# Ordering of the shared `stage` and `side` tiles around the Vector engine's residual adds and block transposes

A Trainium2 kernel in raw Bass, reviewed for correctness before it was run.

## The reference

~~~python
import math
import jax, jax.numpy as jnp
from jax import lax
import numpy as np
D_MODEL = 2048
BATCH = 1
SEQ = 256
DEPTH = 1
N_MIXERS = 3
EPS = 1e-6
PLE_DIM = 256
D_FF = -(-8 * D_MODEL // (3 * 256)) * 256
SB_HEAD_DIM = 128
SB_HEADS = D_MODEL // SB_HEAD_DIM
Q_BLOCK = 128
S5_GROUP = 16
S5_GROUPS = D_MODEL // S5_GROUP
S5_STATE = 64
S5_CHUNK = 128
ML_HEADS = 8
ML_QK_DIM = D_MODEL // ML_HEADS // 2
ML_V_DIM = D_MODEL // ML_HEADS
ML_NQK = ML_HEADS * ML_QK_DIM
ML_IN = 2 * ML_NQK + 2 * D_MODEL + 2 * ML_HEADS
ML_CHUNK = 128
N_SB = (DEPTH + 2) // N_MIXERS
N_S5 = (DEPTH + 1) // N_MIXERS
N_ML = DEPTH // N_MIXERS
kernel_name = "hybrid_sb_s5_mlstm_trunk"
def rms_norm(x, g):
    xf = x.astype(jnp.float32)
    y = xf * lax.rsqrt(jnp.mean(xf * xf, axis=-1, keepdims=True) + EPS)
    return (y * g.astype(jnp.float32)).astype(x.dtype)
def split_heads(t, n, d):
    b, l, _ = t.shape
    return t.reshape(b, l, n, d).transpose(0, 2, 1, 3)
def stick_breaking_attention(h, w_in, q_gain, k_gain, w_out):
    bsz, seq, _ = h.shape
    q, k, v = jnp.split(h @ w_in, 3, axis=-1)
    q = rms_norm(split_heads(q, SB_HEADS, SB_HEAD_DIM), q_gain).astype(jnp.float32)
    k = rms_norm(split_heads(k, SB_HEADS, SB_HEAD_DIM), k_gain).astype(jnp.float32)
    v = split_heads(v, SB_HEADS, SB_HEAD_DIM).astype(jnp.float32)
    q = q * (SB_HEAD_DIM ** -0.5)
    nb = seq // Q_BLOCK
    q_blocks = q.reshape(bsz, SB_HEADS, nb, Q_BLOCK, SB_HEAD_DIM).transpose(2, 0, 1, 3, 4)
    key_pos = jnp.arange(seq)
    def block(args):
        qb, b = args
        z = jnp.einsum('bhqd,bhkd->bhqk', qb, k)
        q_pos = b * Q_BLOCK + jnp.arange(Q_BLOCK)
        strict = key_pos[None, :] < q_pos[:, None]
        log_1m = jnp.where(strict, jax.nn.log_sigmoid(-z), 0.0)
        rest = lax.cumsum(log_1m, axis=3, reverse=True) - log_1m
        a = jnp.where(strict, jnp.exp(jax.nn.log_sigmoid(z) + rest), 0.0)
        return jnp.einsum('bhqk,bhkd->bhqd', a, v)
    o = lax.map(block, (q_blocks, jnp.arange(nb)))
    o = o.transpose(1, 0, 3, 2, 4).reshape(bsz, seq, D_MODEL).astype(h.dtype)
    return o @ w_out
def s5_layer(h, w_in, lam_re, lam_im, log_dt, b_re, b_im, c_re, c_im, d_skip, w_glu, w_out):
    bsz, seq, _ = h.shape
    f32 = jnp.float32
    u = (h @ w_in).astype(f32).reshape(bsz, seq, S5_GROUPS, S5_GROUP)
    dt = jnp.exp(log_dt.astype(f32))[:, None]
    lr, li = lam_re.astype(f32), lam_im.astype(f32)
    mag = jnp.exp(lr * dt)
    ar, ai = mag * jnp.cos(li * dt), mag * jnp.sin(li * dt)
    den = lr * lr + li * li
    cr = ((ar - 1.0) * lr + ai * li) / den
    ci = (ai * lr - (ar - 1.0) * li) / den
    br, bi = b_re.astype(f32), b_im.astype(f32)
    bbr = cr[..., None] * br - ci[..., None] * bi
    bbi = cr[..., None] * bi + ci[..., None] * br
    cre, cim, dsk = c_re.astype(f32), c_im.astype(f32), d_skip.astype(f32)
    nc = seq // S5_CHUNK
    u_c = u.reshape(bsz, nc, S5_CHUNK, S5_GROUPS, S5_GROUP).transpose(1, 2, 0, 3, 4)
    a_r = jnp.broadcast_to(ar, (S5_CHUNK, bsz, S5_GROUPS, S5_STATE))
    a_i = jnp.broadcast_to(ai, (S5_CHUNK, bsz, S5_GROUPS, S5_STATE))
    def combine(e1, e2):
        a1r, a1i, x1r, x1i = e1
        a2r, a2i, x2r, x2i = e2
        return (a2r * a1r - a2i * a1i, a2r * a1i + a2i * a1r,
                a2r * x1r - a2i * x1i + x2r, a2r * x1i + a2i * x1r + x2i)
    def chunk_step(carry, uc):
        sr, si = carry
        bur = jnp.einsum('gpc,tbgc->tbgp', bbr, uc)
        bui = jnp.einsum('gpc,tbgc->tbgp', bbi, uc)
        pr, pi, xr, xi = lax.associative_scan(combine, (a_r, a_i, bur, bui), axis=0)
        xr = xr + pr * sr - pi * si
        xi = xi + pr * si + pi * sr
        y = (jnp.einsum('gcp,tbgp->tbgc', cre, xr) - jnp.einsum('gcp,tbgp->tbgc', cim, xi)
             + dsk * uc)
        return (xr[-1], xi[-1]), y
    init = (jnp.zeros((bsz, S5_GROUPS, S5_STATE), f32), jnp.zeros((bsz, S5_GROUPS, S5_STATE), f32))
    _, y = lax.scan(chunk_step, init, u_c)
    y = y.transpose(2, 0, 1, 3, 4).reshape(bsz, seq, D_MODEL).astype(h.dtype)
    g = jax.nn.gelu(y)
    g = g * jax.nn.sigmoid(g @ w_glu)
    return g @ w_out
def mlstm_layer(h, w_in, gate_bias, head_gain, w_out):
    bsz, seq, _ = h.shape
    f32 = jnp.float32
    proj = h @ w_in
    q, k, v, o, gi = jnp.split(proj, [ML_NQK, 2 * ML_NQK, 2 * ML_NQK + D_MODEL, 2 * ML_NQK + 2 * D_MODEL], axis=-1)
    q = split_heads(q, ML_HEADS, ML_QK_DIM).astype(f32)
    k = split_heads(k, ML_HEADS, ML_QK_DIM).astype(f32) * (ML_QK_DIM ** -0.5)
    v = split_heads(v, ML_HEADS, ML_V_DIM).astype(f32)
    gates = gi.astype(f32) + gate_bias.astype(f32)
    i_pre = gates[..., :ML_HEADS].transpose(0, 2, 1)
    log_f = jax.nn.log_sigmoid(gates[..., ML_HEADS:]).transpose(0, 2, 1)
    nc = seq // ML_CHUNK
    def to_chunks(t):
        t = t.reshape(bsz, ML_HEADS, nc, ML_CHUNK, *t.shape[3:])
        return jnp.moveaxis(t, 2, 0)
    causal = jnp.tril(jnp.ones((ML_CHUNK, ML_CHUNK), dtype=bool))
    def step(carry, xs):
        c_st, n_st, m_st = carry
        qc, kc, vc, ic, fc = xs
        bcum = jnp.cumsum(fc, axis=-1)
        dmat = jnp.where(causal, bcum[..., :, None] - bcum[..., None, :] + ic[..., None, :], -jnp.inf)
        inter = bcum + m_st[..., None]
        m_row = jnp.maximum(jnp.max(dmat, axis=-1), inter)
        w = jnp.exp(dmat - m_row[..., None])
        w_inter = jnp.exp(inter - m_row)
        s = jnp.einsum('bhtd,bhsd->bhts', qc, kc) * w
        num = (jnp.einsum('bhts,bhsv->bhtv', s, vc)
               + w_inter[..., None] * jnp.einsum('bhtd,bhdv->bhtv', qc, c_st))
        den = jnp.sum(s, axis=-1) + w_inter * jnp.einsum('bhtd,bhd->bht', qc, n_st)
        h_t = num / jnp.maximum(jnp.abs(den), jnp.exp(-m_row))[..., None]
        b_last = bcum[..., -1]
        dec = b_last[..., None] - bcum + ic
        m_new = jnp.maximum(b_last + m_st, jnp.max(dec, axis=-1))
        wk = jnp.exp(dec - m_new[..., None])
        carry_scale = jnp.exp(b_last + m_st - m_new)
        c_new = carry_scale[..., None, None] * c_st + jnp.einsum('bhsd,bhsv->bhdv', kc * wk[..., None], vc)
        n_new = carry_scale[..., None] * n_st + jnp.einsum('bhs,bhsd->bhd', wk, kc)
        return (c_new, n_new, m_new), h_t
    init = (jnp.zeros((bsz, ML_HEADS, ML_QK_DIM, ML_V_DIM), f32),
            jnp.zeros((bsz, ML_HEADS, ML_QK_DIM), f32),
            jnp.zeros((bsz, ML_HEADS), f32))
    _, hs = lax.scan(step, init, (to_chunks(q), to_chunks(k), to_chunks(v), to_chunks(i_pre), to_chunks(log_f)))
    hs = jnp.moveaxis(hs, 0, 2).reshape(bsz, ML_HEADS, seq, ML_V_DIM).transpose(0, 2, 1, 3)
    hs = rms_norm(hs, head_gain).reshape(bsz, seq, D_MODEL).astype(h.dtype)
    hs = jax.nn.sigmoid(o) * hs
    return hs @ w_out
def swiglu(h, w_gate, w_up, w_down):
    return (jax.nn.silu(h @ w_gate) * (h @ w_up)) @ w_down
def setup_inputs(seed: int = 0) -> dict:
    key = jax.random.key(seed)
    ks = iter(jax.random.split(key, 40))
    def nrm(shape, scale):
        return jax.random.normal(next(ks), shape, jnp.float32) * scale
    D = D_MODEL
    G, P, GS = S5_GROUPS, S5_STATE, S5_GROUP
    n_idx = jnp.arange(P, dtype=jnp.float32)
    f_bias = jnp.linspace(3.0, 6.0, ML_HEADS, dtype=jnp.float32)
    return {
        "x": nrm((BATCH, SEQ, D), 1.0),
        "p": nrm((DEPTH, BATCH, SEQ, PLE_DIM), 1.0),
        "norm_mix": 1.0 + nrm((DEPTH, D), 0.02),
        "norm_ffn": 1.0 + nrm((DEPTH, D), 0.02),
        "sb_w_in": nrm((N_SB, D, 3 * D), D ** -0.5),
        "sb_q_gain": 1.0 + nrm((N_SB, SB_HEAD_DIM), 0.02),
        "sb_k_gain": 1.0 + nrm((N_SB, SB_HEAD_DIM), 0.02),
        "sb_w_out": nrm((N_SB, D, D), D ** -0.5),
        "s5_w_in": nrm((N_S5, D, D), D ** -0.5),
        "s5_lam_re": -0.5 * jnp.exp(nrm((N_S5, G, P), 0.05)),
        "s5_lam_im": math.pi * n_idx + nrm((N_S5, G, P), 0.05),
        "s5_log_dt": jax.random.uniform(next(ks), (N_S5, G), jnp.float32, math.log(1e-3), math.log(1e-1)),
        "s5_b_re": nrm((N_S5, G, P, GS), (2 * GS) ** -0.5),
        "s5_b_im": nrm((N_S5, G, P, GS), (2 * GS) ** -0.5),
        "s5_c_re": nrm((N_S5, G, GS, P), (2 * P) ** -0.5),
        "s5_c_im": nrm((N_S5, G, GS, P), (2 * P) ** -0.5),
        "s5_d": nrm((N_S5, G, GS), 1.0),
        "s5_w_glu": nrm((N_S5, D, D), D ** -0.5),
        "s5_w_out": nrm((N_S5, D, D), D ** -0.5),
        "ml_w_in": nrm((N_ML, D, ML_IN), D ** -0.5),
        "ml_gate_bias": jnp.concatenate([jnp.zeros((ML_HEADS,), jnp.float32), f_bias])[None, :] + nrm((N_ML, 2 * ML_HEADS), 0.1),
        "ml_head_gain": 1.0 + nrm((N_ML, ML_HEADS, ML_V_DIM), 0.02),
        "ml_w_out": nrm((N_ML, D, D), D ** -0.5),
        "ffn_w_gate": nrm((DEPTH, D, D_FF), D ** -0.5),
        "ffn_w_up": nrm((DEPTH, D, D_FF), D ** -0.5),
        "ffn_w_down": nrm((DEPTH, D_FF, D), D_FF ** -0.5),
        "ple_norm": 1.0 + nrm((DEPTH, D), 0.02),
        "ple_w_gate": nrm((DEPTH, D, D), D ** -0.5),
        "ple_w_proj": nrm((DEPTH, PLE_DIM, D), PLE_DIM ** -0.5),
    }
def reference(x, p, norm_mix, norm_ffn, sb_w_in, sb_q_gain, sb_k_gain, sb_w_out,
              s5_w_in, s5_lam_re, s5_lam_im, s5_log_dt, s5_b_re, s5_b_im, s5_c_re, s5_c_im,
              s5_d, s5_w_glu, s5_w_out, ml_w_in, ml_gate_bias, ml_head_gain, ml_w_out,
              ffn_w_gate, ffn_w_up, ffn_w_down, ple_norm, ple_w_gate, ple_w_proj):
    for i in range(DEPTH):
        kind, j = i % N_MIXERS, i // N_MIXERS
        hn = rms_norm(x, norm_mix[i])
        if kind == 0:
            y = stick_breaking_attention(hn, sb_w_in[j], sb_q_gain[j], sb_k_gain[j], sb_w_out[j])
        elif kind == 1:
            y = s5_layer(hn, s5_w_in[j], s5_lam_re[j], s5_lam_im[j], s5_log_dt[j], s5_b_re[j], s5_b_im[j],
                         s5_c_re[j], s5_c_im[j], s5_d[j], s5_w_glu[j], s5_w_out[j])
        else:
            y = mlstm_layer(hn, ml_w_in[j], ml_gate_bias[j], ml_head_gain[j], ml_w_out[j])
        x = x + y
        x = x + swiglu(rms_norm(x, norm_ffn[i]), ffn_w_gate[i], ffn_w_up[i], ffn_w_down[i])
        gate = jax.nn.sigmoid(rms_norm(x, ple_norm[i]) @ ple_w_gate[i])
        x = x + gate * (p[i] @ ple_w_proj[i])
    return x
_drawn_inputs = setup_inputs
def setup_inputs(seed=0):
    import zlib
    import numpy as np
    out = dict(_drawn_inputs(seed))
    spreads = {}
    factors = {'norm_mix': 4.145, 'norm_ffn': 4.869, 'sb_q_gain': 8.0, 'sb_k_gain': 8.0, 'ple_norm': 8.0}
    for name, (base, spread) in spreads.items():
        noise = np.random.default_rng([zlib.crc32(name.encode()), seed]).standard_normal(out[name].shape)
        drawn = base * np.exp(spread * noise) if base else spread * noise
        out[name] = __import__('jax').numpy.asarray(drawn.astype(out[name].dtype))
    for name, factor in factors.items():
        out[name] = (out[name] * factor).astype(out[name].dtype)
    return out
~~~

## The kernel before

This version failed with a data race:

~~~text
RaceCondition: Single-core race (core 0)
WRITE(stage) without proper synchronization with prior op READ(stage) which is DVE instruction #317, but this WRITE is only synchronized with DVE instructions through #316.
Prior Instruction I-3176 : DVE StreamTranspose wait:S[acc_free01]>=9 out=[dt.float32@side_set:[[1024, 32], [128, 2], [256, 4], [1, 32]]] in=[dt.float32@stage_set:[[1024, 32], [128, 8], [1, 32]]] 
Current Instruction I-3204 : DVE TensorTensor wait:S[half_done]>=14 out=[dt.float32@stage_set:[[1024, 128], [1, 512]]] in=[dt.float32@acc10_set:[[512, 128], [1, 512]], dt.float32@x_set+512:[[4096, 128], [1, 512]]] op=AluOpType.add  update:S[acc_free10]++1
~~~

Parts that the change does not touch are left out, as marked.

~~~python
import itertools
from contextlib import ExitStack
import numpy as np
import concourse.bass as bass
from concourse import mybir
F32 = mybir.dt.float32
F32R = mybir.dt.float32r
ACT = mybir.ActivationFunctionType
ALU = mybir.AluOpType
AX_X = mybir.AxisListType.X
P = 128
NT = 512
WARM = 4, 9
RING = 4
EPS = 1e-6
ROW = 512
MASKED = -1e30
def trunk(nc, x_in, p_in, g_mix, g_ffn, w_in, g_q, g_k, w_o, w_gate, w_up, w_down, g_ple, w_pg, w_pp, out):
    _, SEQ, D = x_in.shape
    TB = SEQ // P
    KD = D // P
    FF = w_gate.shape[1]
    KF = FF // P
    KP = w_pp.shape[0] // P
    HD = g_q.shape[1]
    HEADS = D // HD
    HG = NT // HD
    GROUPS = HEADS // HG
    XN = D // NT
    FN = FF // NT
    CB = NT // P
    assert TB == 2 and HD == P and D % NT == 0 and FF % NT == 0 and KP == 2 and KD == 16 and HG == 4
    D_UNITS = [[2 * i, 2 * i + 1] for i in range(KD // 2)]
    F_UNITS = ([[2 * i, 2 * i + 1] for i in range(6)] + [[c] for c in range(12, 16)]
               + [[2 * i, 2 * i + 1] for i in range(8, KF // 2)])
    G_UNITS = [[2 * i, 2 * i + 1] for i in range(5)] + [[c] for c in range(10, KD)]
    DU, FU, EU = len(D_UNITS), len(F_UNITS), len(G_UNITS) + 1
    AU = 3 * DU
    CU = 2 * DU
    B_HEAD = [(t, D_UNITS[u]) for t in range(2) for u in range(6)] + [(t, D_UNITS[u]) for t in range(2) for u in (6, 7)]
    BH = len(B_HEAD)
    B_END = [B_HEAD.index((t, D_UNITS[7])) for t in range(2)]
    assert all(n % RING == 0 for n in (AU, CU, FU, EU, BH, DU))
    A0 = 0
    B0 = A0 + GROUPS * AU
    B2 = B0 + BH
    C0 = B2 + (XN - 2) * DU
    D0 = C0 + FN * CU
    E0 = D0 + XN * FU
    TA, TBO = 0, 3 * GROUPS
    TC = TBO + XN
    TD = TC + 2 * FN
    TE = TD + XN
# ... lines 54 to 58 left out
    X_ROUNDS = KD // 2 + 1
    B_LEFT = [(0, B_P0 + 1), (1, B_P1 + 1), (0, B_P0 + 2), (1, B_P1 + 2)]
    SETS0 = X_ROUNDS + 4 * GROUPS
    SETS0_T0, SETS0_T1 = (X_ROUNDS + 1) // 2 + 4 * GROUPS, X_ROUNDS // 2
    C_SET, E_SET = 0, 1
    LAST = XN - 1
    F_TURN, H_TURN, P_TURN = 0, LAST, LAST + FN
    A_EVERY, B_EVERY = 3, 2
    R_AT, W_AT = 3, 6
    Q = 32
    QN = P // Q
    QUADRANTS = list(itertools.product(range(QN), range(QN)))
    TURN_AT, TURN_UNITS = 2, 5
    TURN_HI, TURN_LO = TURN_AT + TURN_UNITS + 1, TURN_AT + TURN_UNITS + 2
    B_ADD, B_TURN, B_UNITS, B_HI, B_LO = (0, 5, 11), (1, 7, 13), 4, (5, 11, 17), (6, 12, 18)
    with ExitStack() as ctx:
        def sb(name, shape, dt=F32, where=ctx):
            return where.enter_context(nc.sbuf_tensor(name, shape, dt, align_bytes=32))
        def row(name, shape, dt=F32, where=ctx):
            return where.enter_context(nc.sbuf_tensor(name, shape, dt, align_bytes=ROW))
        def sem(name):
            return ctx.enter_context(nc.semaphore(name))
# ... lines 81 to 90 left out
        MIX, FFN, PLE, QG, KG = 0, KD, 2 * KD, 3 * KD, 3 * KD + 1
# ... lines 92 to 128 left out
        acc = [[ctx.enter_context(nc.psum_tensor(f"acc{i}{tb}", [P, NT], F32)) for tb in range(TB)] for i in range(2)]
        Z = ctx.enter_context(nc.psum_tensor("Z", [P, NT], F32))
        R = ctx.enter_context(nc.psum_tensor("R", [P, NT], F32))
        T = [ctx.enter_context(nc.psum_tensor(f"T{i}", [P, 2, SEQ], F32)) for i in range(2)]
        O = T[1]
# ... lines 134 to 150 left out
        turned_hi = sem("turned_hi")
        side_ready = sem("side_ready")
        side_hi_ready = sem("side_hi_ready")
        side_lo_ready = sem("side_lo_ready")
# ... lines 155 to 179 left out
        out_done = sem("out_done")
        def left(eng, pair, tiles):
            for tb in range(TB):
                eng.wait_ge(acc_free[pair][tb], tiles)
        def rounds_of_set(k):
            return SETS0_T0 + k + 1, SETS0_T1 + k + 1
# ... lines 186 to 189 left out
        def _(sp):
# ... lines 191 to 220 left out
            for u, (t, blocks) in enumerate(B_HEAD):
                load(B0 + u, u, blocks, w_o[:, t * NT:(t + 1) * NT])
            with nc.Fori(0, XN - 2, engines=[mybir.EngineType.SP], hint_back_edge=True) as n:
                for u in range(DU):
                    load(B2 + n * DU + u, u, D_UNITS[u], w_o[:, 2 * NT:][:, bass.ts(n, NT)])
            with nc.Fori(0, FN, engines=[mybir.EngineType.SP], hint_back_edge=True) as j:
                for part, w in enumerate((w_gate, w_up)):
                    for u in range(DU):
                        load(C0 + j * CU + part * DU + u, u, D_UNITS[u], w[:, bass.ts(j, NT)])
            with nc.Fori(0, XN, engines=[mybir.EngineType.SP], hint_back_edge=True) as n:
                for u in range(FU):
                    load(D0 + n * FU + u, u, F_UNITS[u], w_down[:, bass.ts(n, NT)])
            with nc.Fori(0, XN, engines=[mybir.EngineType.SP], hint_back_edge=True) as n:
                for u, blocks in enumerate(G_UNITS):
                    load(E0 + n * EU + u, u, blocks, w_pg[:, bass.ts(n, NT)])
                load(E0 + n * EU + EU - 1, EU - 1, list(range(KP)), w_pp[:, bass.ts(n, NT)])
        @block.gpsimd
        def _(pool):
            HALF_MS = TB * HG
# ... lines 240 to 263 left out
            NORM_STEPS = 8
            HEAD_STEPS = 9
# ... lines 266 to 275 left out
            def head_norm(n, scale, step, pair_before, tiles_before):
# ... lines 277 to 287 left out
                for tb in range(TB):
# ... lines 289 to 291 left out
                    last.then_inc(pool_step if tb == 0 else head_scale_ready, 1)
            def store_x(t, pair, tiles):
                left(pool, pair, tiles)
                pool.tensor_copy(x[:, :, bass.ts(t, NT)], stage[:, :, :]).then_inc(x_stored, 1)
            norm(0, 0)
# ... lines 297 to 302 left out
            for t in range(XN):
                store_x(t, *B_LEFT[t])
            norm(1, heads_end)
            with nc.Fori(0, XN, engines=[mybir.EngineType.Pool], hint_back_edge=True) as t:
# ... lines 307 to 309 left out
        def _(act):
# ... lines 311 to 332 left out
            def side_hi(k, t, gain):
                act.wait_ge(side_ready, k + 1)
                for i in range(CB):
                    c = t * CB + i
                    last = act.activation(xT[0][:, bass.ds(c, 1), :].rearrange("p a s -> p (a s)"), side[:, i, :], ACT.Copy,
                                          scale=gains[:, bass.ds(gain + c, 1)])
                last.then_inc(side_hi_ready, 1)
            def square_tile(t, pair, tiles, done):
                left(act, pair, tiles)
                for tb in range(TB):
                    act.wait_ge(x_ssq_ready, done * TB + tb)
                    act.activation(junk[:, :], stage[:, tb, :], ACT.Square,
                                   accum_out=x_ssq[:, bass.ds(t, 1), tb:tb + 1].rearrange("p a b -> p (a b)")).then_inc(x_ssq_ready, 1)
            def square_heads(U, tile, n, pair):
                act.wait_ge(head_ssq_ready, n)
                act.wait_ge(half_done, tile + 1)
                act.activation(squares[:, 0, :], acc[pair][0][:, :], ACT.Square)
                act.wait_ge(unit_used, U + 1)
                act.activation(squares[:, 1, :], acc[pair][1][:, :], ACT.Square).then_inc(squares_ready, 1)
            def turn_heads(to, gain, r, pair_of_heads):
                act.wait_ge(T_ready, X_ROUNDS + r + 1)
# ... lines 354 to 413 left out
            for u, (t, blocks) in enumerate(B_HEAD):
                hi(B0 + u, u, len(blocks))
                if u == 1:
                    keep_v(GROUPS - 1, B0 - 1)
                attend(u, GROUPS - 1, B_EVERY)
            for u in range(2 * DU):
                hi(B2 + u, u, 2)
                for t in range(LAST):
                    if u == B_ADD[t] + 1:
                        square_tile(t, *B_LEFT[t], XN + t)
                    if u == B_HI[t]:
                        side_hi(F_TURN + t, t, FFN)
            def hidden_hi(j):
                act.wait_ge(side_ready, H_TURN + j + 1)
                act.activation(hT[0][:, bass.ds(j * CB, CB), :], side[:, :, :], ACT.Copy).then_inc(side_hi_ready, 1)
            def gate_up(j, first=False):
                U0 = C0 + j * CU
                for u in range(CU):
                    hi(U0 + u, u, 2)
                    for t in range(LAST):
                        if first and u == B_HI[t] - 2 * DU:
                            side_hi(F_TURN + t, t, FFN)
                    if first and u == 3:
                        square_tile(LAST, *B_LEFT[LAST], 2 * XN - 1)
                    if first and u == 5:
                        turn_tile(LAST, FFN, C_SET)
                    if not first and u == TURN_HI:
                        hidden_hi(j - 1)
                    if u == DU + 2:
                        act.wait_ge(rstd_ready, 2)
                        if first:
                            act.wait_ge(T_ready, SETS0 + 2 * C_SET + 2)
                            act.wait_ge(x_stored, XN)
                        else:
                            act.wait_ge(side_ready, H_TURN + j)
                        for tb in range(TB):
                            if tb == 0:
# ... lines 451 to 458 left out
            def down(n, first=False):
                for u in range(FU):
                    hi(D0 + n * FU + u, u, len(F_UNITS[u]))
                    if u == 3 and not first:
                        square_tile(n - 1, 0, D_P0 + n, 2 * XN + n - 1)
                    if u == TURN_HI:
                        if first:
                            hidden_hi(FN - 1)
                        else:
                            side_hi(P_TURN + n - 1, n - 1, PLE)
            down(0, first=True)
            with nc.Fori(1, XN, engines=[mybir.EngineType.Activation], hint_back_edge=True) as n:
                down(n)
            def gate_out(n, U):
                act.wait_ge(rstd_ready, 3)
                act.wait_ge(x_stored, 2 * XN)
                act.wait_ge(T_ready, SETS0 + 2 * E_SET + 2)
                act.wait_ge(x_final, n * TB)
                for tb in range(TB):
# ... lines 478 to 488 left out
            def embed(n, first=False):
                U0 = E0 + n * EU
                for u in range(EU):
                    hi(U0 + u, u, len(G_UNITS[u]) if u < EU - 1 else KP)
                    if first and u == 3:
                        square_tile(XN - 1, 0, E_P0, 3 * XN - 1)
                    if first and u == 5:
                        turn_tile(XN - 1, PLE, E_SET)
                    if not first and u == 1:
                        gate_out(n - 1, U0 - 2)
# ... lines 499 to 501 left out
            with nc.Fori(1, XN, engines=[mybir.EngineType.Activation], hint_back_edge=True) as n:
                embed(n)
            gate_out(XN - 1, E0 + XN * EU - 2)
            store_out(XN - 1)
            act.wait_ge(out_done, 16 * XN * TB)
        @block.vector
        def _(dve):
# ... lines 509 to 523 left out
            def sum_heads(n):
                dve.wait_ge(squares_ready, n + 1)
                dve.wait_ge(head_scale_ready, n)
                dve.reduce_sum(head_ssq[:, :], squares[:, :, :].rearrange("p t (h d) -> p (t h) d", d=HD),
                               AX_X).then_inc(head_ssq_ready, 1)
            def norm_heads(n, pair, rounds):
                dve.wait_ge(head_scale_ready, n + 1)
                dve.wait_ge(T_ready, X_ROUNDS + rounds)
                for tb in range(TB):
                    factor = head_scale[:, tb * HG:(tb + 1) * HG].unsqueeze(2).broadcast_to([P, HG, HD])
                    dve.tensor_tensor(normed[:, tb, :].rearrange("p (h d) -> p h d", d=HD),
                                      acc[pair][tb][:, :].rearrange("p (h d) -> p h d", d=HD),
                                      factor, ALU.mult).then_inc(acc_free[pair][tb], 1)
            def turn_heads(to, gain, r, pair_of_heads):
                part = slice(2 * pair_of_heads, 2 * pair_of_heads + 2)
# ... lines 539 to 550 left out
                dve.wait_ge(softplus_ready, h + 1)
                dve.wait_ge(neg_lo_ready, h)
                dve.scalar_tensor_tensor(out=neg_log_1m[:, :], in0=Z[:, 0:3 * P], scalar=0.0, in1=softplus[:, :],
                                         op0=ALU.max, op1=ALU.add).then_inc(log_1m_ready, 1)
                dve.scalar_tensor_tensor(out=weight[i][:, :], in0=Z[:, 0:3 * P], scalar=0.0, in1=softplus[:, :],
                                         op0=ALU.min, op1=ALU.subtract).then_inc(z_free, 1)
                dve.wait_ge(log_1m_ready, h + 1)
                dve.tensor_copy(neg[0][:, :], neg_log_1m[:, :]).then_inc(neg_hi_ready, 1)
                dve.wait_ge(neg_hi_ready, h + 1)
                dve.tensor_tensor(neg[1][:, :], neg_log_1m[:, :], neg[0][:, :].bitcast(F32),
                                  ALU.subtract).then_inc(neg_lo_ready, 1)
            def exponent(h, i):
                dve.wait_ge(rest_ready, h + 1)
                dve.wait_ge(z_free, h + 1)
                dve.tensor_tensor(weight[i][:, :], weight[i][:, :], R[:, 0:3 * P], ALU.subtract).then_inc(exponent_ready, 1)
            def weights_lo(h, i):
                dve.wait_ge(weight_hi_ready, h + 1)
                parts = weight_parts[i % 2]
                dve.tensor_tensor(parts[1][:, :], weight[i][:, :], parts[0][:, :].bitcast(F32),
                                  ALU.subtract).then_inc(weight_lo_ready, 1)
            def keep_o(h):
                dve.wait_ge(oT_hi_ready, h + 1)
                dve.tensor_tensor(oT[1][:, bass.ds(h, 1), :].rearrange("p a s -> p (a s)"), O[:, 0, :],
                                  oT[0][:, bass.ds(h, 1), :].rearrange("p a s -> p (a s)").bitcast(F32),
                                  ALU.subtract).then_inc(oT_ready, 1)
            def attend(u, g, every):
                for h in range(HG):
                    if u == every * h + W_AT + 3:
                        keep_o(g * HG + h)
                    if u == every * h + R_AT + 4:
                        weights_lo(g * HG + h, h)
                    if u == every * h + R_AT + 3:
                        exponent(g * HG + h, h)
                    if u == every * h + 3:
                        log_terms(g * HG + h, h)
            def group(g, first=False):
                U0 = A0 + g * AU
                for u in range(AU):
                    if first and u < DU:
                        dve.wait_ge(turned_hi, u + 1)
                        turn_block(2 * u, MIX, u % 2, 0)
                        turn_block(2 * u + 1, MIX, u % 2, 1).then_inc(T_free[u % 2], 1)
                    lo(U0 + u, u, 2)
                    if first and u == DU + 1:
                        dve.wait_ge(gains_turned, 2)
                        dve.tensor_copy(gains[:, KD:], Z[:, KD:3 * KD + 2]).then_inc(gains_ready, 1)
                        dve.wait_ge(gains_ready, 2)
                    if first and u == DU:
                        dve.wait_ge(turned_hi, X_ROUNDS)
                        dve.tensor_tensor(pT[1][:, :, :], T[0][:, :, :], pT[0][:, :, :].bitcast(F32),
                                          ALU.subtract).then_inc(T_free[0], 1)
                    if first and u == DU + 1:
                        dve.wait_ge(consts_ready, 3)
                        for part, value in ((later[:, :], masks[:, 0, :]), (ones[:, :], masks[:, 1, :]),
                                            (unseen[:, 0, :], masks[:, 2, :]), (unseen[:, 1, :], masks[:, 2, :]),
                                            (ident_r[:, :], ident[:, :])):
                            dve.tensor_copy(part, value).then_inc(parts_ready, 1)
                    if first and 1 <= u <= DU:
                        t, tb = (u - 1) // 2, (u - 1) % 2
                        for half in range(2):
                            dve.wait_ge(x_loaded[2 * t + half], 16)
                        dve.wait_ge(x_ssq_ready, u - 1)
                        part = x[:, tb, t * NT:(t + 1) * NT]
                        dve.tensor_tensor_reduce(junk[:, :], part, part, 1.0, 0.0, ALU.mult, ALU.add,
                                                 x_ssq[:, t, tb:tb + 1]).then_inc(x_ssq_ready, 1)
                    if not first:
                        if u == 1:
                            keep_v(g - 1)
                        attend(u, g - 1, A_EVERY)
                    for part, (to, gain) in enumerate(((qT, QG), (kT, KG))):
                        end = (part + 1) * DU - 1
                        if u == end + 3:
                            sum_heads(2 * g + part)
                        if u == end + 6:
                            norm_heads(2 * g + part, part, 4 * g + 2 * part)
                        if u == end + 8:
                            turn_heads(to, gain, 4 * g + 2 * part, 0)
                        if u == min(end + 10, AU - 1):
                            turn_heads(to, gain, 4 * g + 2 * part + 1, 1)
            dve.wait_ge(gains_turned, 1)
            dve.tensor_copy(gains[:, 0:KD], Z[:, 0:KD]).then_inc(gains_ready, 1)
            dve.wait_ge(gains_ready, 1)
            group(0, first=True)
            with nc.Fori(1, GROUPS, engines=[mybir.EngineType.DVE], hint_back_edge=True) as g:
                group(g)
            def add_residual(t, tile, U, pair, k, stores):
                dve.wait_ge(T_ready, SETS0 + 2 * k)
                dve.wait_ge(x_stored, stores)
                dve.wait_ge(x_ssq_ready, (stores + XN) * TB)
                for tb in range(TB):
                    if tb == 0:
                        dve.wait_ge(half_done, tile + 1)
                    else:
                        dve.wait_ge(unit_used, U + 1)
                    dve.tensor_tensor(stage[:, tb, :], acc[pair][tb][:, :], x[:, tb, bass.ts(t, NT)],
                                      ALU.add).then_inc(acc_free[pair][tb], 1)
            for u, (t, blocks) in enumerate(B_HEAD):
                lo(B0 + u, u, len(blocks))
                if u == 1:
                    keep_v(GROUPS - 1)
                attend(u, GROUPS - 1, B_EVERY)
            def turn_side(i, n, pair, tiles):
                if i == 0:
                    left(dve, pair, tiles)
                for a, b in QUADRANTS[i * QN * QN // n:(i + 1) * QN * QN // n]:
                    last = dve.transpose(
                        side[b * Q:(b + 1) * Q, :, :].rearrange("p c (t s) -> p t c s", t=TB)[:, :, :, a * Q:(a + 1) * Q],
                        stage[a * Q:(a + 1) * Q, :, :].rearrange("p t (c s) -> p t c s", s=P)[:, :, :, b * Q:(b + 1) * Q])
                if i == n - 1:
                    last.then_inc(side_ready, 1)
            def side_lo(k, t, gain):
                dve.wait_ge(side_hi_ready, k + 1)
                for i in range(CB):
                    c = t * CB + i
                    last = dve.scalar_tensor_tensor(
                        out=xT[1][:, bass.ds(c, 1), :].rearrange("p a s -> p (a s)"), in0=side[:, i, :],
                        scalar=gains[:, bass.ds(gain + c, 1)],
                        in1=xT[0][:, bass.ds(c, 1), :].rearrange("p a s -> p (a s)").bitcast(F32),
                        op0=ALU.mult, op1=ALU.subtract)
                last.then_inc(side_lo_ready, 1)
            def tiles_of_b(step):
                for t in range(LAST):
                    if step == B_LO[t]:
                        side_lo(F_TURN + t, t, FFN)
                    if step == B_ADD[t]:
                        add_residual(t, TBO + t, (B0 + B_END[0], B0 + B_END[1], B2 + DU - 1)[t], B_LEFT[t][0], 0, t)
                    if B_TURN[t] <= step < B_TURN[t] + B_UNITS:
                        turn_side(step - B_TURN[t], B_UNITS, *B_LEFT[t])
            for u in range(2 * DU):
                lo(B2 + u, u, 2)
                tiles_of_b(u)
            def hidden_lo(j):
                dve.wait_ge(side_hi_ready, H_TURN + j + 1)
                dve.tensor_tensor(hT[1][:, bass.ds(j * CB, CB), :], side[:, :, :],
                                  hT[0][:, bass.ds(j * CB, CB), :].bitcast(F32), ALU.subtract).then_inc(side_lo_ready, 1)
            def hidden(j, u):
                if TURN_AT <= u < TURN_AT + TURN_UNITS:
                    turn_side(u - TURN_AT, TURN_UNITS, 1, C_P1 + j + 1)
                if u == TURN_LO:
                    hidden_lo(j)
            def times_up(j, U):
                for tb in range(TB):
                    dve.wait_ge(acc_free[0][tb], C_P0 + j + 1)
                    if tb == 0:
                        dve.wait_ge(half_done, TC + 2 * j + 2)
                    else:
                        dve.wait_ge(unit_used, U + 1)
                    dve.tensor_tensor(stage[:, tb, :], stage[:, tb, :], acc[1][tb][:, :], ALU.mult).then_inc(acc_free[1][tb], 1)
            def gate_up(j, first=False):
                U0 = C0 + j * CU
                for u in range(CU):
                    lo(U0 + u, u, 2)
                    if u == 1:
                        if first:
                            add_residual(LAST, TBO + LAST, C0 - 1, B_LEFT[LAST][0], C_SET, LAST)
                        else:
                            times_up(j - 1, U0 - 1)
                    if first:
                        tiles_of_b(2 * DU + u)
                    if first and u == 5:
                        turn_tile(LAST, FFN, C_SET)
                    if not first:
                        hidden(j - 1, u)
                    if u == DU + 2:
                        for tb in range(TB):
                            dve.wait_ge(sig_ready, TB * j + tb + 1)
                            dve.scalar_tensor_tensor(out=stage[:, tb, :], in0=acc[0][tb][:, :], scalar=rstd2[:, tb:tb + 1],
                                                     in1=stage[:, tb, :], op0=ALU.mult, op1=ALU.mult).then_inc(acc_free[0][tb], 1)
            gate_up(0, first=True)
            with nc.Fori(1, FN, engines=[mybir.EngineType.DVE], hint_back_edge=True) as j:
                gate_up(j)
            def down(n, first=False):
                for u in range(FU):
                    lo(D0 + n * FU + u, u, len(F_UNITS[u]))
                    if u == 1:
                        if first:
                            times_up(FN - 1, D0 - 1)
                        else:
                            add_residual(n - 1, TD + n - 1, D0 + n * FU - 1, 0, C_SET + 1, XN + n - 1)
                    if first:
                        hidden(FN - 1, u)
                    else:
                        if TURN_AT <= u < TURN_AT + TURN_UNITS:
                            turn_side(u - TURN_AT, TURN_UNITS, 0, D_P0 + n)
                        if u == TURN_LO:
                            side_lo(P_TURN + n - 1, n - 1, PLE)
            down(0, first=True)
            with nc.Fori(1, XN, engines=[mybir.EngineType.DVE], hint_back_edge=True) as n:
                down(n)
            def add_embedding(n, U):
                for tb in range(TB):
                    dve.wait_ge(acc_free[0][tb], E_P0 + n + 1)
                    if tb == 0:
                        dve.wait_ge(half_done, TE + 2 * n + 2)
                    else:
                        dve.wait_ge(unit_used, U + 1)
                    dve.tensor_tensor(stage[:, tb, :], stage[:, tb, :], acc[1][tb][:, :], ALU.mult).then_inc(acc_free[1][tb], 1)
                    dve.wait_ge(acc_free[1][tb], E_P1 + n + 1)
                    part = x[:, tb, bass.ts(n, NT)]
                    dve.tensor_tensor(part, part, stage[:, tb, :], ALU.add).then_inc(x_final, 1)
            def embed(n, first=False):
                U0 = E0 + n * EU
                for u in range(EU):
                    lo(U0 + u, u, len(G_UNITS[u]) if u < EU - 1 else KP)
                    if u == 1:
                        if first:
                            add_residual(XN - 1, TD + XN - 1, E0 - 1, 0, E_SET, 2 * XN - 1)
                        else:
                            add_embedding(n - 1, U0 - 1)
                    if first and u == 5:
                        turn_tile(XN - 1, PLE, E_SET)
            embed(0, first=True)
            with nc.Fori(1, XN, engines=[mybir.EngineType.DVE], hint_back_edge=True) as n:
                embed(n)
            add_embedding(XN - 1, E0 + XN * EU - 1)
        @block.tensor
        def _(pe):
            TERMS = ((0, 0), (0, 1), (1, 0))
            def products(U, u, parts, blocks, pair, start, stop, before):
                pe.wait_ge(lo_ready, U + 1)
                for tb in range(TB):
                    if start:
                        pe.wait_ge(acc_free[pair][tb], before)
                    for i, c in enumerate(blocks):
                        for n, (a, w) in enumerate(TERMS):
                            last = pe.matmul(acc[pair][tb][:, :], parts[a][:, c, tb * P:(tb + 1) * P],
                                             w_parts[w][:, slot(u), i, :],
                                             start=(start and i == 0 and n == 0),
                                             stop=(stop and i == len(blocks) - 1 and n == 2))
                    if tb == TB - 1:
                        last.then_inc(unit_used, 1)
                    elif stop:
                        last.then_inc(half_done, 1)
            def turn(b, source, pairs, before):
                pe.wait_ge(T_free[b], before)
                for k in range(2):
                    for tb in range(TB):
                        last = pe.transpose(T[b][:, k, tb * P:(tb + 1) * P],
                                            source[:, tb, (pairs + k) * P:(pairs + k + 1) * P], ident[:, :])
                last.then_inc(T_ready, 1)
            def turn_stage(k, *stages):
                for pair, tiles in stages:
                    left(pe, pair, tiles)
                turn(0, stage, 0, SETS0_T0 + k)
                turn(1, stage, 2, SETS0_T1 + k)
            def three(out_ap, stationary, moving, start, stop):
                for n, (a, b) in enumerate(TERMS):
                    last = pe.matmul(out_ap, stationary[a], moving[b], start=(start and n == 0),
                                     stop=(stop and n == 2), skip_group_check=True)
                return last
            def scores(h, i, g):
                left_T0 = (X_ROUNDS + 1) // 2 + 4 * (g + 1)
                pe.wait_ge(T_free[0], left_T0)
                pe.wait_ge(z_free, h)
                q = [part[:, i, :] for part in qT]
                k = [part[:, i, :] for part in kT]
                own = Z[:, 0:3 * P].rearrange("p (b q) -> p b q", q=P)[:, 0:3:2, :]
                pe.matmul(own, ident_r[:, :], unseen[:, :, :], start=True, stop=False, skip_group_check=True)
                three(Z[:, 0:2 * P], [a[:, 0:P] for a in k], q, False, False)
                three(Z[:, 2 * P:3 * P], [a[:, P:2 * P] for a in k], [a[:, P:2 * P] for a in q],
                      False, True).then_inc(z_ready, 1)
            def rest(h, i):
                pe.wait_ge(neg_lo_ready, h + 1)
                pe.wait_ge(exponent_ready, h)
                for n, part in enumerate(neg_parts[i % 2]):
                    pe.matmul(R[:, 0:3 * P], later[:, :], part[:, :], start=(n == 0), stop=False)
                    last = pe.matmul(R[:, P:2 * P], ones[:, :], part[:, 2 * P:3 * P], start=False, stop=(n == 1))
                last.then_inc(rest_ready, 1)
            def weigh(h, i, g):
                pe.wait_ge(weight_lo_ready, h + 1)
                left(pe, 0, A_P0 + 2 * (g + 1))
                pe.wait_ge(oT_ready, h)
                w = weight_parts[i % 2]
                head = slice(i * HD, (i + 1) * HD)
                three(O[:, 0, :], [a[:, 0, head] for a in v], [a[:, 0:2 * P] for a in w], True, False)
                three(O[:, 0, P:2 * P], [a[:, 1, head] for a in v], [a[:, 2 * P:3 * P] for a in w],
                      False, True).then_inc(o_ready, 1)
            def attend(u, g, every):
                for h in range(HG):
                    if u == every * h + W_AT:
                        weigh(g * HG + h, h, g)
                    if u == every * h + R_AT:
                        rest(g * HG + h, h)
                    if u == every * h:
                        scores(g * HG + h, h, g)
            def turn_input(r):
                if r < KD // 2:
                    pe.wait_ge(x_loaded[r], 16)
                    turn(r % 2, x, 2 * r, r // 2)
                else:
                    pe.wait_ge(p_loaded, 16)
                    turn(0, p_sb, 0, r // 2)
# ... lines 843 to 878 left out
            for u, (t, blocks) in enumerate(B_HEAD):
                attend(u, GROUPS - 1, B_EVERY)
                if blocks[-1] >= HEADS - HG:
                    pe.wait_ge(oT_ready, blocks[-1] + 1)
                products(B0 + u, u, oT, blocks, t, blocks[0] == 0, blocks[-1] == KD - 1, (B_P0, B_P1)[t])
            for n in range(XN - 2):
                pair, tiles = B_LEFT[n + 2]
                for u in range(DU):
                    products(B2 + n * DU + u, u, oT, D_UNITS[u], pair, u == 0, u == DU - 1, tiles - 1)
            def gate_up(j, first=False):
                for u in range(CU):
                    part, k = divmod(u, DU)
                    if first and u == 2:
                        turn_stage(C_SET, B_LEFT[LAST])
                    if first and part == 0:
                        t = D_UNITS[k][-1] // CB
                        if t < LAST:
                            pe.wait_ge(side_lo_ready, F_TURN + t + 1)
                        else:
                            pe.wait_ge(T_free[k % 2], rounds_of_set(C_SET)[k % 2])
                    products(C0 + j * CU + u, u, xT, D_UNITS[k], part, k == 0, k == DU - 1, (C_P0, C_P1)[part] + j)
            gate_up(0, first=True)
            with nc.Fori(1, FN, engines=[mybir.EngineType.PE], hint_back_edge=True) as j:
                gate_up(j)
            def down(n, first=False):
                for u in range(FU):
                    if first and u == 0:
                        pe.wait_ge(side_lo_ready, H_TURN + FN - 1)
                    if first and F_UNITS[u][0] == KF - CB:
                        pe.wait_ge(side_lo_ready, H_TURN + FN)
                    products(D0 + n * FU + u, u, hT, F_UNITS[u], 0, u == 0, u == FU - 1, D_P0 + n)
            down(0, first=True)
            with nc.Fori(1, XN, engines=[mybir.EngineType.PE], hint_back_edge=True) as n:
                down(n)
            def embed(n, first=False):
                for u in range(EU):
                    U = E0 + n * EU + u
                    if first and u == 2:
                        turn_stage(E_SET, (0, E_P0))
                    if u < EU - 1:
                        if first:
                            t, b = divmod(G_UNITS[u][-1] // 2, 2)
                            if t < LAST:
                                pe.wait_ge(side_lo_ready, P_TURN + t + 1)
                            else:
                                pe.wait_ge(T_free[b], rounds_of_set(E_SET)[b])
                        products(U, u, xT, G_UNITS[u], 0, u == 0, u == EU - 2, E_P0 + n)
                    else:
# ... lines 927 to 930 left out
_INS = ["x", "p", "norm_mix", "norm_ffn", "sb_w_in", "sb_q_gain", "sb_k_gain", "sb_w_out",
        "ffn_w_gate", "ffn_w_up", "ffn_w_down", "ple_norm", "ple_w_gate", "ple_w_proj"]
_FLAT = ("sb_w_in", "sb_w_out", "ffn_w_gate", "ffn_w_up", "ffn_w_down", "ple_w_gate", "ple_w_proj")
def kernel(**inputs):
# ... lines 935 to 938 left out
    for name in _INS:
# ... lines 940 to 943 left out
        args.append(nc.dram_tensor(f"in_{name}", a.shape, mybir.dt.from_np(a.dtype), kind="ExternalInput").ap())
    out = nc.dram_tensor("out_0", inputs["x"].shape, F32, kind="ExternalOutput").ap()
# ... lines 946 to 949 left out
~~~

## The change

The kernel adds each residual tile into the single `stage` buffer. Pool stores it, the Scalar engine squares it, and the Vector engine's 32×32 transposes turn it into `side`. The previous build let the next residual add overwrite `stage` with no wait on those transposes. The change gives `add_residual` a `sides` argument and a `dve.wait_ge(side_ready, sides)`, so each call waits until every earlier turn has finished reading `stage`.

~~~diff
--- before.py
+++ after.py
@@ -632,10 +632,11 @@
             dve.wait_ge(gains_ready, 1)
             group(0, first=True)
             with nc.Fori(1, GROUPS, engines=[mybir.EngineType.DVE], hint_back_edge=True) as g:
                 group(g)
-            def add_residual(t, tile, U, pair, k, stores):
+            def add_residual(t, tile, U, pair, k, sides, stores):
                 dve.wait_ge(T_ready, SETS0 + 2 * k)
+                dve.wait_ge(side_ready, sides)
                 dve.wait_ge(x_stored, stores)
                 dve.wait_ge(x_ssq_ready, (stores + XN) * TB)
                 for tb in range(TB):
                     if tb == 0:
@@ -672,9 +673,9 @@
                 for t in range(LAST):
                     if step == B_LO[t]:
                         side_lo(F_TURN + t, t, FFN)
                     if step == B_ADD[t]:
-                        add_residual(t, TBO + t, (B0 + B_END[0], B0 + B_END[1], B2 + DU - 1)[t], B_LEFT[t][0], 0, t)
+                        add_residual(t, TBO + t, (B0 + B_END[0], B0 + B_END[1], B2 + DU - 1)[t], B_LEFT[t][0], 0, F_TURN + t, t)
                     if B_TURN[t] <= step < B_TURN[t] + B_UNITS:
                         turn_side(step - B_TURN[t], B_UNITS, *B_LEFT[t])
             for u in range(2 * DU):
                 lo(B2 + u, u, 2)
@@ -701,9 +702,9 @@
                 for u in range(CU):
                     lo(U0 + u, u, 2)
                     if u == 1:
                         if first:
-                            add_residual(LAST, TBO + LAST, C0 - 1, B_LEFT[LAST][0], C_SET, LAST)
+                            add_residual(LAST, TBO + LAST, C0 - 1, B_LEFT[LAST][0], C_SET, F_TURN + LAST, LAST)
                         else:
                             times_up(j - 1, U0 - 1)
                     if first:
                         tiles_of_b(2 * DU + u)
@@ -725,9 +726,9 @@
                     if u == 1:
                         if first:
                             times_up(FN - 1, D0 - 1)
                         else:
-                            add_residual(n - 1, TD + n - 1, D0 + n * FU - 1, 0, C_SET + 1, XN + n - 1)
+                            add_residual(n - 1, TD + n - 1, D0 + n * FU - 1, 0, C_SET + 1, P_TURN + n - 1, XN + n - 1)
                     if first:
                         hidden(FN - 1, u)
                     else:
                         if TURN_AT <= u < TURN_AT + TURN_UNITS:
@@ -753,9 +754,9 @@
                 for u in range(EU):
                     lo(U0 + u, u, len(G_UNITS[u]) if u < EU - 1 else KP)
                     if u == 1:
                         if first:
-                            add_residual(XN - 1, TD + XN - 1, E0 - 1, 0, E_SET, 2 * XN - 1)
+                            add_residual(XN - 1, TD + XN - 1, E0 - 1, 0, E_SET, P_TURN + LAST, 2 * XN - 1)
                         else:
                             add_embedding(n - 1, U0 - 1)
                     if first and u == 5:
                         turn_tile(XN - 1, PLE, E_SET)
~~~

## The check

The check is the build for the chip, then a run in the instruction-level simulator with its race detector on. The run must end, and the outputs must be finite and agree with the reference within bounds. The ways it can end:

A. it passes
B. a data race: two accesses to the same memory (SBUF, PSUM or DRAM) that nothing orders, a PSUM bank conflict among them
C. a semaphore race: a wait that different increments can meet, or an increment or clear that is not ordered with a wait and can change what the wait sees
D. deadlock or hang: instructions wait on each other for ever, whether the build finds the cycle, the simulator stops, or the run times out
E. NaN or inf turns up in an output or on the way
F. wrong values: finite, but they differ from the reference by more than the check allows
G. a read of memory that was never written or still holds another tile's data, or an access out of bounds
H. the build refuses the kernel: no space, an operand or instruction that the hardware rules do not allow, or a check of the builder such as low-precision accumulation
I. the chip stops the program with an error

## The review, before the run

**The reported hazard on `stage`.** The transposes of tile 0 run at steps 1 to 4 (`B_TURN[0]=1`, `B_UNITS=4`), and only the last increments `side_ready`. At step 5, `add_residual(1)` now waits for `F_TURN + 1 = 1`, which covers all sixteen transposes. Tile 2 waits for 2 and LAST waits for 3; tile 2's turn ends at step 16, before LAST's add at step 17. This race is closed.

**Counts on `side_ready`.** There are 3 F turns, 11 hidden turns and 3 P turns, so the total is 17. `down(n)` waits for `P_TURN + n - 1 = 13 + n`, which is 14 to 16 and already reached. `embed` waits for `P_TURN + LAST = 17`, also reached. The wait of 0 for tile 0 is trivial. No deadlock follows, because each awaited increment is earlier in DVE order.

**Other readers of `stage`.**
- Pool is covered by `x_stored >= stores`.
- The squares are covered by `x_ssq_ready >= (stores + XN) * TB`, which is 10 for tile 1.
- PE turns are covered by `T_ready`, 25 before and 27 after the C set.
- In `gate_up`, the Scalar engine waits for `side_ready >= H_TURN + j` before it writes `stage`. DVE then follows through `sig_ready`. Safe.
- `add_embedding` is covered by `x_final` and `acc_free`.

**`side`, writes after the Scalar engine's read.** `side_lo` waits for `side_hi_ready >= k + 1`, so the Scalar engine has finished with `side` before DVE turns the next tile.

**`side`, writes after DVE's own read.** This place deserves the least trust. `side_lo(0)` runs at step 6 (`B_LO[0]`) and reads `in0=side[:, i, :]`. `turn_side` for tile 1 starts at step 7 (`B_TURN[1]`) and writes `side[b * Q:(b + 1) * Q, :, :]`.

Its only wait is `left(dve, pair, tiles)`, that is `acc_free[1][tb] >= 5`. That fifth increment comes from `add_residual(1)` at step 5, before `side_lo(0)` in DVE order. It says nothing about the reads at step 6.

No other wait fills the gap:
- `lo(B2+7)` comes first at step 7. The old report shows what such a call gives. At step 5, DVE was known only through #316, which fits `lo(B2+1)` four ring slots back, just before the first transpose. At step 7 that reaches about `lo(B2+3)`. Even `lo(B2+6)` would not help, since it is issued before `side_lo(0)`.
- `side_lo_ready` is incremented by `side_lo`, but its visible waits are all on PE, from phase C on. DVE never waits on it.
- The Scalar engine's work near steps 6 and 7 (`square_tile(1)`, `hi`) depends on `add_residual(1)`, not on `side_lo`.
- The new wait asks for `side_ready >= 1`, which covers the transposes of tile 0 and not the later reads of their output.

The tool message shows that the detector reports a DVE write after a DVE read when no semaphore covers the read, even about twenty instructions apart. This is the same class of hazard on another buffer. Tile 2 repeats it: add at 11, `side_lo(1)` at 12, turn at 13.

The later phases escape because there the add or multiply that a turn waits on comes after the previous low part. `hidden_lo` is at u=9, `times_up` at the next u=1, and the turn at u=2 waits on `times_up`. `down` has the same shape. Only phase B places the add that a `turn_side` waits on before the previous low part.

**Read after write on `side` and `xT`.** `side_lo` is ordered behind the transposes through `side_ready` and `side_hi_ready`. The old PE readers of `xT` are covered through `half_done`.

**Build, values, NaN.** The patch adds only a wait; shapes, dtypes and arithmetic are unchanged. Loop-register sums of this form already occur. Nothing in it threatens numerics or initialisation.

Chances: A 6%, B 87%, C 1%, D 2%, E 0.5%, F 1.5%, G 1%, H 0.5%, I 0.5%.

Forecast: B.

## The result

The version failed with a data race.

~~~text
RaceCondition: Single-core race (core 0)
WRITE(side) without proper synchronization with prior op READ(side) which is DVE instruction #340, but this WRITE is only synchronized with DVE instructions through #338.
Prior Instruction I-3212 : DVE TensorScalarPtr wait:S[side_hi_ready]>=1 out=[dt.float32r@xT_lo_set:[[4096, 128], [1, 256]]] in=[dt.float32@side_set:[[1024, 128], [1, 256]], dt.float32@gains_set+16:[[50, 128], [1, 1]], dt.float32@xT_hi_set:[[4096, 128], [1, 256]]] op0=AluOpType.mult reverse0=False op1=AluOpType.subtract reverse1=False apply_transpose=False is_tensor_scalar_addr=False is_scalar_tensor_tensor=True is_tensor_tensor_scan=False negate_second_output=False 
Current Instruction I-3220 : DVE StreamTranspose wait:S[acc_free11]>=5 out=[dt.float32@side_set:[[1024, 32], [128, 2], [256, 4], [1, 32]]] in=[dt.float32@stage_set:[[1024, 32], [128, 8], [1, 32]]] 
~~~

## The repair

A later version passed the same check. Against the failing version:

~~~diff
--- before.py
+++ after.py
@@ -644,21 +644,22 @@
                     else:
                         dve.wait_ge(unit_used, U + 1)
                     dve.tensor_tensor(stage[:, tb, :], acc[pair][tb][:, :], x[:, tb, bass.ts(t, NT)],
                                       ALU.add).then_inc(acc_free[pair][tb], 1)
             for u, (t, blocks) in enumerate(B_HEAD):
                 lo(B0 + u, u, len(blocks))
                 if u == 1:
                     keep_v(GROUPS - 1)
                 attend(u, GROUPS - 1, B_EVERY)
-            def turn_side(i, n, pair, tiles):
+            def turn_side(k, i, n, pair, tiles):
                 if i == 0:
                     left(dve, pair, tiles)
+                    dve.wait_ge(side_lo_ready, k)
                 for a, b in QUADRANTS[i * QN * QN // n:(i + 1) * QN * QN // n]:
                     last = dve.transpose(
                         side[b * Q:(b + 1) * Q, :, :].rearrange("p c (t s) -> p t c s", t=TB)[:, :, :, a * Q:(a + 1) * Q],
                         stage[a * Q:(a + 1) * Q, :, :].rearrange("p t (c s) -> p t c s", s=P)[:, :, :, b * Q:(b + 1) * Q])
                 if i == n - 1:
                     last.then_inc(side_ready, 1)
             def side_lo(k, t, gain):
                 dve.wait_ge(side_hi_ready, k + 1)
                 for i in range(CB):
@@ -670,29 +671,29 @@
                         op0=ALU.mult, op1=ALU.subtract)
                 last.then_inc(side_lo_ready, 1)
             def tiles_of_b(step):
                 for t in range(LAST):
                     if step == B_LO[t]:
                         side_lo(F_TURN + t, t, FFN)
                     if step == B_ADD[t]:
                         add_residual(t, TBO + t, (B0 + B_END[0], B0 + B_END[1], B2 + DU - 1)[t], B_LEFT[t][0], 0, F_TURN + t, t)
                     if B_TURN[t] <= step < B_TURN[t] + B_UNITS:
-                        turn_side(step - B_TURN[t], B_UNITS, *B_LEFT[t])
+                        turn_side(F_TURN + t, step - B_TURN[t], B_UNITS, *B_LEFT[t])
             for u in range(2 * DU):
                 lo(B2 + u, u, 2)
                 tiles_of_b(u)
             def hidden_lo(j):
                 dve.wait_ge(side_hi_ready, H_TURN + j + 1)
                 dve.tensor_tensor(hT[1][:, bass.ds(j * CB, CB), :], side[:, :, :],
                                   hT[0][:, bass.ds(j * CB, CB), :].bitcast(F32), ALU.subtract).then_inc(side_lo_ready, 1)
             def hidden(j, u):
                 if TURN_AT <= u < TURN_AT + TURN_UNITS:
-                    turn_side(u - TURN_AT, TURN_UNITS, 1, C_P1 + j + 1)
+                    turn_side(H_TURN + j, u - TURN_AT, TURN_UNITS, 1, C_P1 + j + 1)
                 if u == TURN_LO:
                     hidden_lo(j)
             def times_up(j, U):
                 for tb in range(TB):
                     dve.wait_ge(acc_free[0][tb], C_P0 + j + 1)
                     if tb == 0:
                         dve.wait_ge(half_done, TC + 2 * j + 2)
                     else:
                         dve.wait_ge(unit_used, U + 1)
@@ -726,19 +727,19 @@
                     if u == 1:
                         if first:
                             times_up(FN - 1, D0 - 1)
                         else:
                             add_residual(n - 1, TD + n - 1, D0 + n * FU - 1, 0, C_SET + 1, P_TURN + n - 1, XN + n - 1)
                     if first:
                         hidden(FN - 1, u)
                     else:
                         if TURN_AT <= u < TURN_AT + TURN_UNITS:
-                            turn_side(u - TURN_AT, TURN_UNITS, 0, D_P0 + n)
+                            turn_side(P_TURN + n - 1, u - TURN_AT, TURN_UNITS, 0, D_P0 + n)
                         if u == TURN_LO:
                             side_lo(P_TURN + n - 1, n - 1, PLE)
             down(0, first=True)
             with nc.Fori(1, XN, engines=[mybir.EngineType.DVE], hint_back_edge=True) as n:
                 down(n)
             def add_embedding(n, U):
                 for tb in range(TB):
                     dve.wait_ge(acc_free[0][tb], E_P0 + n + 1)
                     if tb == 0:
~~~

## Why

**The fault.** At steps 1 to 18, the last of them in phase C, three residual tiles pass through one `side` buffer. `turn_side` writes it, the Scalar engine reads it in `side_hi`, and DVE reads it again in `side_lo`. In the failing version the next turn's only wait is `left(dve, pair, tiles)`, which looks at `acc_free`. The change did not make this gap: `turn_side` and `side_lo` read the same before it, and the earlier run stopped at the add of step 5.

**The two instructions.** The prior read, I-3212, waits for `side_hi_ready>=1`. It reads `side` at offset 0 and `gains_set+16`, which is `FFN + 0` since `FFN` is `KD` = 16. It is therefore the first of the four instructions of `side_lo(F_TURN + 0, 0, FFN)`, issued at step 6 (`B_LO[0]`). The current write, I-3220, waits for `acc_free11>=5`. It is the first transpose of tile 1's turn at step 7 (`B_TURN[1]`).

**The arithmetic.** The earlier report calls the first transpose of tile 0 #317. Count each `lo` as one DVE instruction and count no waits:

- Tile 0's sixteen transposes at steps 1 to 4, with `lo` at steps 2 to 5 between and after them, take #317 to #336.
- The two adds of `add_residual(1)` at step 5 are #337 and #338.
- `lo(B2+6)` is #339.
- `side_lo(0)` is #340 to #343.
- `lo(B2+7)` is #344, and the reported write is #345.

Both numbers of the message fall out. The second add, #338, is the one that raises `acc_free[1][1]` to 5, and that is exactly what the transpose waits for. The read #340 was issued after it, so the wait cannot cover it.

The wait that the change added does not help. `side_ready >= 1` says that tile 0's transposes are complete. It says nothing of the later read of what they wrote. That wait did its own work: the run got past the add that the earlier report named.

By the code tile 2 has the same gap, with the add at 11, `side_lo(1)` at 12 and the turn at 13. The tool stopped at the first report.

**The repair.** The line that removes the fault is `dve.wait_ge(side_lo_ready, k)` at `i == 0` of `turn_side`, together with `F_TURN + t` passed in `tiles_of_b`. `side_lo` raises `side_lo_ready` on its last instruction. With `k` = 1 for tile 1 and 2 for tile 2, the turn starts only after the previous low part is complete. The reads of the Scalar engine were already covered, since `side_lo` itself waits for `side_hi_ready`.

This is a cure. The wait names the completion of the very reads that the transposes overwrite. It cannot deadlock, because each awaited increment comes earlier in DVE's own order.

The values passed elsewhere agree with the increments. Turn `H_TURN + j` follows 3 + j low parts, and turn `P_TURN + n - 1` follows 13 + n of them. By the code shown those waits add no ordering. In phases C and D, `times_up` or `add_residual` comes after the previous low part, and the turn already waits for its `acc_free`. There the argument only keeps the helper uniform. The repair touches nothing else.

**Not settled.** The body of `lo` is left out, so one instruction per call is inferred from the fit of the counts. No run shows a repair with the wait only at the phase B call.

## On a chip

No harm is shown. The Trainium skill (the PSUM page) calls VectorE's queue strict FIFO, and by the count above four DVE instructions stand between the first read and the write. The same transpose also overwrites bytes that the last read of `side_lo(0)`, #343, takes, and there only `lo(B2+7)` stands between; nothing shown here says whether that is enough. The stale data that the skill's VectorE page measured without a semaphore came from a read after a write, not from this write after a read; on a chip this was not run.

## The review in hindsight

The forecast was right and named the exact pair: `side_lo(0)` at step 6 against tile 1's `turn_side` at step 7.

The deciding step was to take the turn's one wait, `acc_free[1][1] >= 5`, and ask which instruction raises it: "That fifth increment comes from `add_residual(1)` at step 5, before `side_lo(0)` in DVE order." The tool's #338 is that add. The review then ruled out the other candidates, among them the new `side_ready >= 1`. It also used the earlier report to establish that the detector does not accept program order alone on DVE.

One number could have been firmer. The review only estimated how far the `lo` wait reaches. Counting on from #317, with one DVE instruction assumed for each `lo`, would have placed the second add at #338 and the read at #340 before the run.

## What to carry to other kernels

When a missing wait is added for one buffer, walk the rest of the chain through which the data passes: the buffer that the same instructions write may have the same gap. For each overwrite, find the instruction that raises the awaited semaphore and check that it is the last read itself or is ordered after it, by its own engine's order if both are compute instructions of that engine, or by a further wait if the read is on another engine; a semaphore that marks the write of a buffer does not cover the later reads of it. This holds on one engine too, since the detector here reported a DVE write after a DVE read with only program order between them.
